# A change to a kernel

A Trainium2 kernel in raw Bass for eight cores. Each change is traced through the code before it is run; then its result is given, and at the end why.

## The inputs

From the reference program:

~~~python
D_MODEL = 2048
BATCH = 1
SEQ = 512
DEPTH = 1
MEM_LEN = 256
N_HEADS_A = 8
N_KV_A = 2
HEAD_DIM_A = 128
ATTN_WIDTH = N_HEADS_A * HEAD_DIM_A
KV_WIDTH = N_KV_A * HEAD_DIM_A
IDX_HEADS = 16
IDX_DIM = 64
TOPK_MAX = 256
BLOCK_Q = 128
REL_BUCKETS = 32
REL_MAX_DIST = 128
SSM_WIDTH = D_MODEL // 4
SSM_GROUP = 16
SSM_GROUPS = SSM_WIDTH // SSM_GROUP
SSM_STATE = 64
X_HEADS = 4
X_HEAD_DIM = 128
X_WIDTH = X_HEADS * X_HEAD_DIM
D_FF = (11 * D_MODEL) // 4
CONV_WIDTH = 3
EPS = 1e-6
IN_SPLITS = (ATTN_WIDTH, KV_WIDTH, KV_WIDTH, IDX_HEADS * IDX_DIM, IDX_DIM, IDX_HEADS, SSM_WIDTH, D_MODEL, D_MODEL)
IN_COLS = sum(IN_SPLITS)
kernel_name = "hybrid_dsa_s5_gated_block"
~~~

The reference program's inputs, by name, type and shape, before any split over the cores:

~~~text
x: float32 [1, 512, 2048]
mem: float32 [1, 256, 2048]
rel_bias: float32 [32, 8]
norm_mix: float32 [1, 2048]
w_in: float32 [1, 2048, 7248]
ssm_lambda_re: float32 [1, 32, 64]
ssm_lambda_im: float32 [1, 32, 64]
ssm_log_dt: float32 [1, 32]
ssm_b_re: float32 [1, 32, 64, 16]
ssm_b_im: float32 [1, 32, 64, 16]
ssm_c_re: float32 [1, 32, 16, 64]
ssm_c_im: float32 [1, 32, 16, 64]
ssm_d: float32 [1, 32, 16]
ssm_w_glu: float32 [1, 512, 512]
ssm_b_glu: float32 [1, 512]
w_branch_a: float32 [1, 1024, 2048]
w_branch_b: float32 [1, 512, 2048]
w_out: float32 [1, 2048, 2048]
norm_cross: float32 [1, 2048]
norm_mem: float32 [1, 2048]
w_cross_q: float32 [1, 2048, 512]
w_cross_kv: float32 [1, 2048, 1024]
w_cross_o: float32 [1, 512, 2048]
norm_ffn: float32 [1, 2048]
w_up: float32 [1, 2048, 11264]
ffn_conv_w: float32 [1, 3, 11264]
ffn_conv_b: float32 [1, 11264]
w_down: float32 [1, 5632, 2048]
norm_final: float32 [2048]
~~~

## The kernel

This version passes the check below. Parts that the changes do not touch are left out, as marked.

~~~python
from contextlib import ExitStack
import numpy as np
import concourse.bass as bass
from concourse import mybir
F32 = mybir.dt.float32
F32R = mybir.dt.float32r
ALU = mybir.AluOpType
ACT = mybir.ActivationFunctionType
AX_X = mybir.AxisListType.X
CORES = 8
P = 128
D = 2048
T = 512
KD = D // P
M = 256
MT = M // P
HEADS, KVH, DH = 8, 2, 128
# ... lines 18 to 21 left out
SB = SSM // P
GROUPS, GC, GP = 32, 16, 64
ST = GROUPS * GP // P
XH = 4
DFF = 11 * D // 4
FB = DFF // P
# ... lines 28 to 32 left out
OWN = T // CORES
HALO = 2
WIN = OWN + HALO
FIRST = T - WIN
G = 4
S = 32
SETS = 3
START = [HALO, HALO + S, 0]
LATEST = max(START)
HALF_P = P // 2
PER_BANK = 6
PARTS = [range(j * PER_BANK, min((j + 1) * PER_BANK, KD)) for j in range(3)]
# ... lines 45 to 58 left out
WIDE = 2048
SPLIT = WIDE // 2
RING = 7
QUARTER = KD // 4
INPUTS_AT = 3
UP_PASSES = DFF // (2 * T)
HALF = DFF - UP_PASSES * 2 * T
ENTRIES = 2 * FB
PARAMS = [("g_mix", KD), ("lam_re", ST), ("lam_im", ST), ("log_dt", ST), ("ident", P), ("same_token", P),
          ("g_cross", KD), ("g_mem", KD), ("g_ffn", KD), ("b_glu", SB), ("d_skip", SB), ("halo_on", 1),
          ("pick", G * G), ("conv_b", ENTRIES), ("conv_w", 3 * ENTRIES), ("causal", T)]
PCOL, NPARAM = {}, 0
for _name, _n in PARAMS:
# ... lines 72 to 84 stand in the diff
for _u, (_name, _n) in enumerate(STREAM):
    UNITS.setdefault(_name, []).append(_u)
    SIZES.append(_n)
    OFFSETS.append(_at)
    _at += _n * P
AT = {n: us[0] for n, us in UNITS.items()}
END = {n: us[-1] + 1 for n, us in UNITS.items()}
S5_SLOTS, LATE_SLOTS, MEM_SLOTS = 5, 3, 2
X_SLOT = RING
FIRST_S5 = X_SLOT + 1
# ... lines 95 to 122 stand in the diff
    with ctx:
        def sb(name, shape, dtype=F32):
            return ctx.enter_context(nc.sbuf_tensor(name, [P] + list(shape), dtype))
        def sb_parts(name, shape):
            with nc.sbuf_tensor(name, [P] + list(shape), F32) as plain:
                pass
            return plain, sb(name + "_parts", shape, F32R)
        ring, ring_parts = sb_parts("ring", [RING, WIDE])
# ... lines 131 to 135 left out
        def carve(area, *shapes):
            at, views = 0, []
# ... lines 138 to 143 left out
        late, late_parts = sb_parts("late", [KD * T])
# ... lines 145 to 149 left out
        s_in = sb("s_in", [SB, P])
# ... lines 151 to 161 left out
        bb_re, bb_im, cc, bbt, pw, pw_t, cs, bu, spin, s5t, lo, vsum, hi, xs = carve(s5_area, *shapes)
        ends = sb("ends", [2, SB, PRE])
        state = sb("state", [2, 4, SB])
        y_in = sb("y_in", [SB, WIN])
        y = sb("y", [SB, WIN])
        gel = sb("gel", [SB, WIN])
# ... lines 168 to 170 left out
        sig_b, sig_a = (a.rearrange("p s c -> p (s c)")[:, 0:KD * WIN].rearrange("p (k t) -> p k t", k=KD) for a in (rows, rows_x))
# ... lines 172 to 179 left out
        oc_rows, oc_t, squares = carve(rest, [SETS * P], [SETS * P], [T])
        mem_raw, mem_parts = (a[:, 0:mem_places].rearrange("p (b n k m) -> p b n k m", b=3, n=2, k=QUARTER)
                              for a in (x_area, x_area_parts))
        kct = x_area[:, MEM_SLOTS * WIDE:MEM_SLOTS * WIDE + XH * M].rearrange("p (h m) -> p h m", h=XH)
# ... lines 184 to 186 left out
        bias = vt[:, :, :].rearrange("p t c -> p (t c)").rearrange("p (j c) -> p j c", j=KVH)
        values = rows[:, 0:KVH, :].rearrange("p j t -> p (j t)")
        chain = [bu[:, :, :, :].rearrange("p n j t -> p (n j t)"), vsum[:, :, :, :, :].rearrange("p n j m c -> p (n j m c)")]
        s_last = score[:, :]
        res = s_rows
# ... lines 192 to 195 left out
        mem_norm = sb("mem_norm", [M + MT])
# ... lines 197 to 201 left out
        act_z = acc[:, :, :].rearrange("p s (k t) -> p s k t", k=KD)
        act_x = rows_x.rearrange("p s (k t) -> p s k t", k=KD)
# ... lines 204 to 206 left out
        hidden, newest = carve(x_area[:, MEM_SLOTS * WIDE:], [FB, OWN], [2 * T])
        taps = [relu[:, :, :].rearrange("p a c -> p (a c)"), window[:, :, :].rearrange("p k t -> p (k t)"), newest]
        gate = kit
        padded, = carve(rest, [16, WIN])
        gfin = norm[:, 0:T]
        bank = [ctx.enter_context(nc.psum_tensor(f"bank{i}", [P, T], F32)) for i in range(8)]
        left, right = bank[0:3], bank[3:6]
        s_bank = bank[0:4]
# ... lines 215 to 222 stand in the diff
                sems[name] = ctx.enter_context(nc.semaphore(name))
            return sems[name]
        def col(name, i=0, rows_=slice(0, P)):
            a = PCOL[name][0] + i
            return par[rows_, a:a + 1]
# ... lines 228 to 235 left out
        def query_moves(heads, src):
            own = src[:, :, HALO:WIN].rearrange("p h (s t) -> p h s t", t=S)
            return ((qt[:, 0:2, heads, :].rearrange("p s h t -> p h s t"), own), (qt[:, 2, heads, :], src[:, :, 0:S]))
        def part(a, j):
            return a[:, PARTS[j].start:PARTS[j].stop, :]
        def memory_keys(h):
# ... lines 242 to 255 stand in the diff
            if s < sets - 1:
                eng.wait_ge(sem(f"{name}_set"), s + 1)
            else:
                used(eng, name)
        def high(u, n=SPLIT):
            return ring_parts[:, SLOT[u], SPLIT:SPLIT + n]
        def low(u, n=SPLIT):
            return ring_parts[:, SLOT[u], 0:n]
        block = ctx.enter_context(nc.Block())
        @block.tensor
        def _(pe):
# ... lines 267 to 279 stand in the diff
                pe.wait_ge(sem("w_lo"), SPLITS.index(u) + 1)
                return high(u), low(u)
            def three(out_, l, r, start, stop):
# ... lines 283 to 293 stand in the diff
                        for g in range(G):
                            at = (k % per * G + g) * width
                            ins = mm(banks[n][S * g:S * (g + 1), 0:width], lhs(s, k), w[:, at:at + width],
                                     k == 0, k == tiles - 1)
                        if k == tiles - 1 and s != sets[-1]:
                            ins.then_inc(sem(f"{name}_set"), 1)
                    if k % per == per - 1:
                        ins.then_inc(sem("units_done"), 1)
# ... lines 302 to 308 left out
            def feature_unit(name, k, rhs, banks, ready=lambda j: None):
                units = len(UNITS[name])
                w = need(UNITS[name][k])
                for j, blocks in enumerate(PARTS):
                    if k == 0:
                        ready(j)
                    for b in blocks:
                        at = (b - blocks.start) * WIN
# ... lines 317 to 322 left out
                ins.then_inc(sem("units_done"), 1)
# ... lines 324 to 333 left out
            def s5_turn(q):
                def job():
                    pe.wait_ge(sem("powers_ready"), q + 1)
                    for n in range(2):
                        turn(f"powers{q}{n}", pw[:, n, :, :].rearrange("p j t -> p (j t)"), SB)
                return job
            def s5_past(q):
                def job():
                    pe.wait_ge(sem("s_kept"), QT)
                    for n in range(2):
                        copied(pe, f"powers{q}{n}")
                        b = fill(f"past{q}{n}")
                        for j in range(SB):
                            at = j * P + q * 2 * GC
                            ins = mm(b[:, j * PRE * 2 * GC:(j + 1) * PRE * 2 * GC], pw_t[:, n, j, :],
                                     s_rows[:, :, at:at + 2 * GC], True, True)
                        ended(ins, f"past{q}{n}")
                return job
            def s5_drive(q):
                def job():
                    copied(pe, "s_in")
                    r = slice(2 * GC * q, 2 * GC * (q + 1))
                    for n in range(2):
                        copied(pe, ("b_re", "b_im")[n])
                        b = fill(f"drive{q}{n}")
                        for j in range(SB):
# ... lines 360 to 365 stand in the diff
                    b = fill(f"y{q}")
                    r = slice(2 * GC * q, 2 * GC * (q + 1))
                    for j in range(SB):
                        for n in range(2):
                            ins = mm(b[r, j * WIN:(j + 1) * WIN], cc[:, n, j * SB + q, :], xs[:, n, j, :], n == 0, n == 1)
                    ended(ins, f"y{q}")
                return job
            def dots(s, r):
                def job():
                    for j in range(len(PARTS)):
                        pe.wait_ge(sem(f"q_kept{j}"), QUERY_MOVES[j])
                    pe.wait_ge(sem("index_keys"), 16)
                    b = fill(f"dots{s}{r}")
                    for g in range(G):
                        ins = mm(b[S * g:S * (g + 1), :], qi[:, r * G + g, START[s]:START[s] + S], kit[:, :], True, True)
                    ended(ins, f"dots{s}{r}")
# ... lines 382 to 388 left out
            def spread_mask(s):
                def job():
                    pe.wait_ge(sem("mask_done"), 1)
                    b = fill(f"mask{s}")
                    r = slice(S * s, S * (s + 1))
                    ended(mm(b[:, :], same_token[r, :], mask[r, :], True, True), f"mask{s}")
                return job
            TILES = [(kv, s) for s in range(SETS) for kv in range(KVH)]
            def logits(n):
                def job():
                    kv, s = TILES[n]
                    b = fill(f"logits{n}")
                    ended(mm(b[:, :], qt[:, s, kv * G:(kv + 1) * G, :].rearrange("p h t -> p (h t)"), kt[:, kv, :], True, True), f"logits{n}")
                return job
            def turn_prob(n):
                def job():
                    kv, s = TILES[n]
                    pe.wait_ge(sem("exp_done"), n + 1)
                    turn(f"prob{n}", biasm[:, kv * SETS + s, :], QT)
                return job
            def weigh(n):
                def job():
                    kv, s = TILES[n]
                    copied(pe, f"prob{n}")
                    b = fill(f"attn{n}")
                    for j in range(QT):
                        ins = mm(b[:, 0:P], prob_t[:, n % 2, j * P:(j + 1) * P], vt[:, j, kv * P:(kv + 1) * P],
                                 j == 0, j == QT - 1)
                    ended(ins, f"attn{n}")
                return job
            def mem_norms():
                pe.wait_ge(sem("mem_sq_read"), 4)
                b = fill("mem_norm")
                mm(b[:, 0:M], ones[:, :], mem_sum, True, True)
                for t in range(MT):
                    ins = mm(b[:, M + t:M + t + 1], mem_sum[:, t * P:(t + 1) * P], ones[:, 0:1], True, True)
                ended(ins, "mem_norm")
# ... lines 426 to 434 left out
                ins.then_inc(sem("units_done"), 1)
# ... lines 436 to 445 left out
                ins.then_inc(sem("units_done"), 1)
# ... lines 447 to 461 left out
            for u in range(KD // 2):
# ... lines 463 to 469 left out
                ins.then_inc(sem("units_done"), 1)
# ... lines 471 to 504 left out
            for k in range(KD):
# ... lines 506 to 508 left out
                for job in ga_jobs.get(k, ()):
                    job()
            def gb_ready(j):
                if j == 0:
                    pe.wait_ge(sem("q_kept2"), QUERY_MOVES[2])
# ... lines 514 to 529 stand in the diff
                    if k == 0 and h % 2 == 0:
# ... lines 531 to 565 stand in the diff
                    turn(f"{name}{s}", src[:, s, :], 4)
                def ready(s):
                    if s == 0:
                        turn_set(0)
                        turn_set(1)
                    if s == 1:
                        turn_set(2)
# ... lines 573 to 584 stand in the diff
                if s % 2 == 0:
                    b = fill(f"cross_logits{s // 2}")
                for h in range(XH):
                    at = s * P + h * S
# ... lines 589 to 600 left out
            for s in range(SETS):
                for t in range(MT):
                    for h in range(XH):
                        at = t * P + h * S
                        ins = mm(b[S * h:S * (h + 1), s * P:(s + 1) * P], xprob_t[:, s, at:at + S],
# ... lines 606 to 612 stand in the diff
                    for s in range(SETS):
                        pe.wait_ge(sem(f"up_rows{s}"), p - 1)
                if p == 0:
                    pe.wait_ge(sem("cq_rows"), SETS)
# ... lines 617 to 623 stand in the diff
                pe.wait_ge(sem(f"up_rows{s}"), UP_PASSES)
# ... lines 625 to 631 stand in the diff
        def _(sp):
            def load(u):
                n = SIZES[u]
                src = bass.AP(tensor=wstream.tensor, offset=OFFSETS[u], ap=[[n, P], [1, n]])
                sp.dma_start(slots[SLOT[u]][:, 0:n], src).then_inc(sem(f"raw{SLOT[u]}"), 16)
            for k in range(KD):
                sp.dma_start(xg[:, k, :], xt[:, k, :]).then_inc(sem(f"x_in{k}"), 16)
                if k % 2 == 0 and k // 2 < RING:
                    load(k // 2)
                if k == INPUTS_AT:
                    sp.dma_start(par[:, EARLY:], params[:, EARLY:]).then_inc(sem("params_in"), 16)
            for u in LOADS:
                if BEFORE[u] is not None:
                    sp.wait_ge(sem("units_done"), BEFORE[u] + 1)
                elif SLOT[u] == X_SLOT:
                    used(sp, "values")
                elif SLOT[u] == FIRST_S5:
                    sp.wait_ge(sem("gelu_done"), 1)
                elif SLOT[u] == FIRST_LATE:
                    sp.wait_ge(sem("heads_turned"), KVH * SETS)
# ... lines 652 to 658 stand in the diff
                sp.dma_start(out[:, s, :], rows[:, s, :]).then_inc(sem("out_stored"), 16)
            sp.wait_ge(sem("out_stored"), 32)
        @block.vector
        def _(dve):
# ... lines 663 to 667 left out
            def mult(out_, a, b):
                return nc.vector.tensor_tensor(out_, a, b, ALU.mult)
# ... lines 670 to 676 left out
            def inverse_root(y_, v, t, done, count):
# ... lines 678 to 684 left out
                dve.wait_ge(sem(done), count)
# ... lines 686 to 690 left out
            def split_low(u):
                n = SIZES[u]
                dve.wait_ge(sem("w_hi"), SPLITS.index(u) + 1)
                nc.vector.tensor_tensor(low(u, n), slots[SLOT[u]][:, 0:n], high(u, n).bitcast(F32), ALU.subtract).then_inc(
                    sem("w_lo"), 1)
# ... lines 696 to 786 left out
            read(nc.vector.tensor_copy(s_in[:, :, :], b[:, :].rearrange("p (j t) -> p j t", j=SB)), "s_in")
# ... lines 788 to 830 left out
            def scan(q):
                dve.wait_ge(sem("past_done"), q + 1)
                for j in range(SB):
                    mag = s5p[:, 18, SB * j + q:SB * j + q + 1].to_broadcast([P, P])
                    for n, (z, w) in enumerate(((s1, re), (s2, im))):
                        go(nc.vector.tensor_tensor_scan(z[:, j, :], mag, w[:, j, :], state[:, q % 2, n, j:j + 1], ALU.mult, ALU.add))
                gone()
# ... lines 838 to 851 left out
            def keep_y(q):
                b = filled(dve, f"y{q}")
                r = slice(2 * GC * q, 2 * GC * (q + 1))
                dve.wait_ge(sem("skip_ready"), 1)
                read(plus(y[r, :, :], b[r, 0:SB * WIN].rearrange("p (j t) -> p j t", j=SB), y_in[r, :, :]), f"y{q}")
# ... lines 857 to 949 left out
            for s in range(SETS):
# ... lines 951 to 955 left out
                plus(biasm[:, s, 0:T - d], bias[:, 0, d:], b[:, 0:T - d]).then_inc(sem("masked"), 1)
                read(plus(biasm[:, SETS + s, 0:T - d], bias[:, 1, d:], b[:, 0:T - d]), f"mask{s}")
            TILES = [(kv, s) for s in range(SETS) for kv in range(KVH)]
            def shift(n):
# ... lines 960 to 970 left out
            def normalise(n):
                dve.wait_ge(sem("exp_done"), n + 1)
                step(nc.vector.reciprocal(small[:, 40 + n:41 + n], small[:, 32 + n:33 + n]))
                kv, s = TILES[n]
                b = filled(dve, f"attn{n}")
                read(nc.vector.tensor_scalar(head_out[:, n % 2, :], b[:, 0:P], small[:, 40 + n:41 + n], None, ALU.mult), f"attn{n}")
                copied(dve, f"attn{n}")
                blocks(ya[:, kv * G:(kv + 1) * G, START[s]:START[s] + S],
                       head_out[:, n % 2, :].rearrange("p (b t) -> p b t", t=S)).then_inc(sem("heads_turned"), 1)
                dve.wait_ge(sem("heads_turned"), n + 1)
            def mem_norms():
                b = filled(dve, "mem_norm")
                v, t = mem_chain[:, 0, :], mem_chain[:, 1, :]
                read(nc.vector.tensor_scalar(v, b[:, 0:M + MT], 1.0 / D, EPS, ALU.mult, ALU.add), "mem_norm")
                copied(dve, "mem_norm")
                inverse_root(mem_norm[:, :], v, t, "mem_norm_ready", 1)
            def gelu(part):
# ... lines 988 to 994 left out
                else:
                    dve.wait_ge(sem("gelu_mid"), 1)
                    mult(gel[:, :, :], y[:, :, :], gel[:, :, :]).then_inc(sem("gelu_done"), 1)
# ... lines 998 to 1044 stand in the diff
                read(mult(dst[:, s, :, :].rearrange("p (g i) t -> p i g t", g=G), b, by), f"{name}{s}")
# ... lines 1046 to 1056 stand in the diff
                v, t = small[:, 80:83], small[:, 84:87]
                b = filled(dve, name)
                read(nc.vector.tensor_scalar(v, b[:, 0:SETS], 1.0 / D, EPS, ALU.mult, ALU.add), name)
# ... lines 1060 to 1066 stand in the diff
                sem("cq_rows"), 1)
            dve.wait_ge(sem("cq_rows"), SETS)
            blocks(cq_t, cq_rows).then_inc(sem("cq_turned"), 1)
# ... lines 1070 to 1082 left out
            for s in range(SETS):
                ins = nc.vector.tensor_scalar(oc_rows[:, s * P:(s + 1) * P], b[:, s * P:(s + 1) * P], small[:, 60 + s:61 + s], None,
                                              ALU.mult)
                if s == SETS - 1:
                    read(ins, "cross_out")
                else:
# ... lines 1089 to 1095 stand in the diff
                n = 4 if p < UP_PASSES else 2
                w = n * P
                e = 16 * p
                banks = (left, right)[p % 2]
                dve.wait_ge(sem("up_set"), 2 * p + 2)
                nc.vector.tensor_scalar(rows[:, 1, 0:w], banks[1][:, 0:w], small[:, 93:94], None, ALU.mult).then_inc(
# ... lines 1102 to 1105 left out
                for s in (2, 0, 1):
                    dve.wait_ge(sem(f"up_rows{s}"), p + 1)
                    blocks(padded[:, 0:f, START[s]:START[s] + S], rows[:, s, 0:w].rearrange("p (f t) -> p f t", t=S)).then_inc(
# ... lines 1109 to 1132 left out
        def _(act):
# ... lines 1134 to 1140 left out
            def split_high(u):
                n = SIZES[u]
                act.wait_ge(sem(f"raw{SLOT[u]}"), 16 * USE[u])
                copy(high(u, n), slots[SLOT[u]][:, 0:n]).then_inc(sem("w_hi"), 1)
# ... lines 1145 to 1153 left out
            def s5_inputs():
                for dst, src in ((b_raw[:, 0, :], b_re), (b_raw[:, 1, :], b_im),
                                 (cc[:, 0, :, :].rearrange("p j c -> p (j c)"), c_re),
                                 (cc[:, 1, :, :].rearrange("p j c -> p (j c)"), c_im), (rel_sb, rel), (onehot_sb, onehot)):
                    act.dma_start(dst, src).then_inc(sem("s5_in"), 16)
# ... lines 1159 to 1184 left out
            def s5_drive(q):
                for n in range(2):
                    b = filled(act, f"drive{q}{n}")
                    if q:
                        act.wait_ge(sem("states_ready"), q)
                    read(copy(bu[:, n, :, :], b[:, :].rearrange("p (j t) -> p j t", j=SB)), f"drive{q}{n}")
# ... lines 1191 to 1221 left out
            for dst, src in query_moves(slice(0, PER_BANK), features_of(q_bank, 0)):
                copy(dst, src).then_inc(sem("q_kept0"), 1)
            set_used(act, "q", 2)
            f = features_of(q_bank, 2)
            for h in range(2):
                r = slice(h * ID, (h + 1) * ID)
                copy(qi[r, HEADS + h:IH:2, :], f[r, :, :]).then_inc(sem("q_kept2"), 1)
# ... lines 1229 to 1242 left out
            for i in range(3):
                act.dma_start(mem_raw[:, i, 1, :, :], memt[:, QUARTER * i:QUARTER * (i + 1), :]).then_inc(sem(f"mem_in{i}"), 16)
            for j in range(len(PARTS)):
                set_used(act, "ga", j)
                nc.scalar.activation(part(sig_a, j), features_of(ga_bank, j), ACT.Sigmoid).then_inc(sem("gate_a_done"), 1)
            def mem_square(i):
                act.wait_ge(sem(f"mem_in{i}"), 16)
                if i:
                    act.wait_ge(sem("mem_sq_read"), i)
                else:
                    act.wait_ge(sem("weighed"), SETS * G)
                nc.scalar.activation(mem_sq[:, :, :].rearrange("p a b -> p (a b)"),
                                     mem_raw[:, i % 3, 1, :, :].rearrange("p k m -> p (k m)"), ACT.Square).then_inc(
                    sem("mem_sq_done"), 1)
            def mem_high(i):
                for k in range(QUARTER):
                    ins = copy(mem_parts[:, i % 3, 0, k, :], mem_raw[:, i % 3, 1, k, :], col("g_mem", QUARTER * i + k))
                ins.then_inc(sem("mem_hi_done"), 1)
# ... lines 1261 to 1266 left out
            def exp(n):
                kv, s = TILES[n]
                tile = biasm[:, kv * SETS + s, :]
                act.wait_ge(sem("shifted"), n + 1)
                nc.scalar.activation(tile, tile, ACT.Exp, bias=small[:, 24 + n:25 + n],
                                     accum_out=small[:, 32 + n:33 + n]).then_inc(sem("exp_done"), 1)
            def keep_prob(n):
                b = filled(act, f"prob{n}")
                if n >= 2:
                    filled(act, f"attn{n - 2}")
                read(copy(prob_t[:, n % 2, :], b[:, :]), f"prob{n}")
            def gelu(_):
# ... lines 1279 to 1322 stand in the diff
                    if first + s:
                        act.wait_ge(sem("row_squares"), first + s)
                    nc.scalar.activation(squares, res[:, s, :], ACT.Square, accum_out=small[:, 64 + s:65 + s]).then_inc(
# ... lines 1326 to 1329 left out
            for s in (0, 2):
                set_used(act, "cq", s)
                copy(cq_rows[:, s * P:(s + 1) * P], left[s][:, 0:P], small[:, 88 + s:89 + s]).then_inc(sem("cq_rows"), 1)
            for s in range(SETS):
                b = filled(act, f"cross_logits{s // 2}")
                act.wait_ge(sem("cross_max"), s // 2 + 1)
                ins = nc.scalar.activation(xprob[:, s, :], b[:, s % 2 * M:(s % 2 + 1) * M], ACT.Exp, scale=QS,
                                           bias=small[:, 52 + s:53 + s], accum_out=small[:, 56 + s:57 + s])
# ... lines 1338 to 1347 left out
            for p in range(UP_PASSES + 1):
# ... lines 1349 to 1351 left out
                banks = (left, right)[p % 2]
                for s in (0, 2):
                    if s == 0:
                        act.wait_ge(sem("up_set"), 2 * p + 1)
                    else:
                        act.wait_ge(sem("units_done"), AT["up"] + (KD * (p + 1) if p < UP_PASSES else KD * p + KD // 2))
                    if p:
                        act.wait_ge(sem("up_turned"), SETS * p)
                    copy(rows[:, s, 0:w], banks[s][:, 0:w], small[:, 92 + s:93 + s]).then_inc(sem(f"up_rows{s}"), 1)
# ... lines 1361 to 1534 left out
        first, n = 2 * T * p, (2 * T if p < UP_PASSES else HALF) // G
# ... lines 1536 to 1548 left out
    q, k, v, qi, ki, wi, s, ga, gb = np.split(w_in, cuts[:-1], axis=1)
    up = w_up[:, up_columns()]
    entries = entry_columns()
    hidden = np.concatenate([entries[:, 16 * p:16 * p + (8 if p < UP_PASSES else 4)] for p in range(UP_PASSES + 1)], axis=1)
    down = w_down[hidden.T.reshape(-1)]
    arrays = {"s": tiles(s, 2), "keys": tiles(np.concatenate([ki, wi, k], axis=1), 2), "values": tiles(v, 2),
              "q": tiles(np.concatenate([q, qi], axis=1), 1), "ga": tiles(ga, 1), "gb": tiles(gb, 1), "m": tiles(w_kv, 1),
              "wa": tiles(w_a[rows_of_heads(HEADS)], 1), "glu": tiles(w_glu, 4), "wb": tiles(w_b, 1), "wo": tiles(w_out, 1),
              "cq": tiles(w_q[:, by_quarters(XH, DH)], 4), "co": tiles(w_o[rows_of_heads(XH)], 1), "down": tiles(down, 1)}
    units = {name: list(a) for name, a in arrays.items()}
    units["up"] = [a for p in range(UP_PASSES) for a in tiles(up[:, p * WIDE:(p + 1) * WIDE], 1)]
    units["up"] += list(tiles(up[:, UP_PASSES * WIDE:], 2))
# ... lines 1561 to 1565 left out
    sets = np.stack([x[a:a + S] for a in START])
# ... lines 1567 to 1569 left out
    key = np.arange(T)
# ... lines 1571 to 1632 left out
~~~

## The check

Each version is built for the chip and then run in the instruction-level simulator with its race detector on. The run must end, and the outputs must be finite and agree with the reference within bounds. A version can fail by a data race, a semaphore race, a deadlock, NaN or inf, wrong values, a read of memory that it has not written, or a refusal by the build. The simulator fills memory that was never written with NaN and refuses most reads of bytes that still belong to an earlier tile. The race detector takes semaphore waits and drains, with what follows from them, as order. Queue order serves between TensorE's matmuls and transposes, except in the row-tile case below; on another engine it does not order a compute instruction's write after an earlier compute instruction's read, whatever the distance. It also counts as data races, when nothing orders them, two engines on one PSUM bank and 32-partition quadrant, reads included; two matmuls from different row tiles of one tiling mode into one bank and quadrant; and two Pool instructions in which different Q7 cores both read or both write the same 16 partitions, the cores being counted from each operand's start partition. A wait on an engine's compute instruction covers its earlier compute instructions. Most reads of SBUF or PSUM bytes last written under another tensor's name are refused, padding included.

## Change 1, to the kernel above

~~~diff
--- before.py
+++ after.py
@@ -72,13 +72,19 @@
     PCOL[_name] = (NPARAM, _n)
     NPARAM += _n
 EARLY = PCOL["ident"][0]
+M_FIRST, M_LAST = 4, 3
 STREAM = [("s", SPLIT)] * (KD // 2)
 for _ in range(KD // 2):
     STREAM += [("keys", 2 * KEYS), ("q", WIDE), ("q", WIDE)]
 for _ in range(KD // 2):
     STREAM += [("values", 2 * KVH * P), ("ga", WIDE), ("ga", WIDE)]
-STREAM += ([("gb", WIDE)] * KD + [("m", SPLIT)] * KD
-           + [("wa", WIDE)] * HEADS + [("glu", WIDE)] + [("wb", WIDE)] * SB + [("wo", WIDE)] * KD
+STREAM += [("gb", WIDE)] * KD + [("m", SPLIT)] * M_FIRST
+for _ in range(HEADS // 2):
+    STREAM += [("wa", WIDE)] * 2 + [("m", SPLIT)]
+STREAM += [("glu", WIDE)] + [("m", SPLIT)] * 2 + ([("wb", WIDE)] * 2 + [("m", SPLIT)]) * (SB // 2) + [("m", SPLIT)]
+for _ in range(M_LAST):
+    STREAM += [("wo", WIDE)] * 2 + [("m", SPLIT)]
+STREAM += ([("wo", WIDE)] * (KD - 2 * M_LAST)
            + [("cq", WIDE)] * 4 + [("co", WIDE)] * XH + [("up", WIDE)] * (UP_PASSES * KD + KD // 2) + [("down", WIDE)] * FB)
 UNITS, SIZES, OFFSETS = {}, [], []
 _at = 0
@@ -95,28 +101,26 @@
 FIRST_LATE = FIRST_S5 + S5_SLOTS
 FIRST_MEM = FIRST_LATE + LATE_SLOTS
 SLOTS = FIRST_MEM + MEM_SLOTS
-MEM_RING = 5
 def open_slots(u):
-    name = STREAM[u][0]
-    if u < AT["m"]:
-        return range(RING + 1 if u >= END["values"] + RING else RING)
-    if name == "m":
-        return range(MEM_RING)
-    x_slot = [X_SLOT] if u < AT["up"] + KD else []
-    if u < END["m"] + AHEAD:
-        return list(range(MEM_RING, RING)) + x_slot
-    return list(range(FIRST_S5, SLOTS)) + list(range(RING)) + x_slot
-AHEAD = RING + 1 - MEM_RING
-SLOT, USE, BEFORE, _last = [], [], [], {}
-for _u in range(len(STREAM)):
+    ring = list(range(RING))
+    if u < END["gb"]:
+        return ring + [X_SLOT] if u >= END["values"] + RING else ring
+    if STREAM[u][0] == "m":
+        return ring
+    late = list(range(FIRST_LATE, FIRST_MEM)) if u >= AT["wa"] + RING + 1 else []
+    s5 = list(range(FIRST_S5, FIRST_LATE)) if u >= AT["glu"] + RING + 1 + LATE_SLOTS else []
+    mem = list(range(FIRST_MEM, SLOTS)) if u >= END["m"] + FIRST_MEM else []
+    return late + s5 + mem + ring + ([X_SLOT] if u < AT["up"] + KD else [])
+M_AHEAD = 2.5
+ORDER = sorted(range(len(STREAM)), key=lambda u: u - M_AHEAD if STREAM[u][0] == "m" else u)
+SLOT, USE, BEFORE, _last = {}, {}, {}, {}
+for _u in ORDER:
     _slot = min(open_slots(_u), key=lambda s: _last.get(s, -1))
-    SLOT.append(_slot)
-    USE.append(SLOT.count(_slot))
-    BEFORE.append(_last.get(_slot))
+    SLOT[_u] = _slot
+    USE[_u] = list(SLOT.values()).count(_slot)
+    BEFORE[_u] = _last.get(_slot)
     _last[_slot] = _u
-_early = list(range(AT["m"], AT["m"] + MEM_RING)) + list(range(END["m"], END["m"] + AHEAD))
-LOADS = list(range(RING, AT["m"])) + sorted(_early, key=lambda u: BEFORE[u])
-LOADS += [u for u in range(RING, len(STREAM)) if u not in LOADS]
+LOADS = ORDER[RING:]
 SPLITS = [u for u, (n, _) in enumerate(STREAM) if n in ("s", "keys", "values", "m")]
 def layer(nc, wstream, xt, memt, params, xrows, gfinal, b_re, b_im, c_re, c_im, rel, onehot, strips, out):
     ctx = ExitStack()
@@ -215,8 +219,9 @@
         keys_bank, q_bank = [bank[4], bank[5], bank[3]], [bank[2], bank[1], bank[0]]
         values_bank, ga_bank = [bank[4], bank[5]], [bank[3], bank[2], bank[1]]
         gb_bank = [bank[0], bank[4], bank[5]]
-        mk_bank, mv_bank = [bank[3], bank[2]], [bank[1], bank[0]]
-        wa_bank, glu_bank, wb_bank = [bank[4], bank[5], bank[3]], bank[2], [bank[1], bank[0], bank[2]]
+        mk_bank, mv_bank = [bank[3], bank[2]], [bank[1], bank[6]]
+        wa_bank, wb_bank, wo_bank = [bank[0], bank[4], bank[5]], [bank[0], bank[4], bank[5]], [bank[0], bank[4], bank[5]]
+        glu_bank = bank[7]
         sems = {}
         def sem(name):
             if name not in sems:
@@ -242,14 +247,14 @@
             return mk_bank[h // 2][:, h % 2 * M:(h % 2 + 1) * M]
         fills = {}
         def filled(eng, name):
-            n = fills[name]
-            eng.wait_ge(sem(f"side_done{n % 2}"), n // 2 + 1)
-            return bank[6 + n % 2]
+            b, n = fills[name]
+            eng.wait_ge(sem(f"side_done{b}"), n + 1)
+            return bank[6 + b]
         def read(ins, name):
-            return ins.then_inc(sem(f"side_read{fills[name] % 2}"), 1)
+            return ins.then_inc(sem(f"side_read{fills[name][0]}"), 1)
         def copied(eng, name):
-            n = fills[name]
-            eng.wait_ge(sem(f"side_read{n % 2}"), n // 2 + 1)
+            b, n = fills[name]
+            eng.wait_ge(sem(f"side_read{b}"), n + 1)
         def used(eng, name):
             eng.wait_ge(sem("units_done"), END[name])
         def set_used(eng, name, s, sets=SETS):
@@ -267,13 +272,19 @@
             def need(u):
                 pe.wait_ge(sem(f"raw{SLOT[u]}"), 16 * USE[u])
                 return slots[SLOT[u]]
+            places = [0, 1]
+            filled_so_far = [0, 0]
             def fill(name):
-                n = fills[name] = len(fills)
-                if n >= 2:
-                    pe.wait_ge(sem(f"side_read{n % 2}"), n // 2)
-                return bank[6 + n % 2]
+                b = places.pop(0)
+                places.append(b)
+                n = filled_so_far[b]
+                filled_so_far[b] += 1
+                fills[name] = (b, n)
+                if n:
+                    pe.wait_ge(sem(f"side_read{b}"), n)
+                return bank[6 + b]
             def ended(ins, name):
-                ins.then_inc(sem(f"side_done{fills[name] % 2}"), 1)
+                ins.then_inc(sem(f"side_done{fills[name][0]}"), 1)
             def mm(out_, lhs, rhs, start, stop):
                 return nc.tensor.matmul(out_, lhs, rhs, start=start, stop=stop)
             def need_parts(u):
@@ -283,11 +294,11 @@
                 mm(out_, l[0], r[0], start, False)
                 mm(out_, l[0], r[1], False, False)
                 return mm(out_, l[1], r[0], False, stop)
-            def run(name, first, units, per, width, lhs, banks, sets=range(SETS), side={}, ready=lambda s: None):
-                tiles = units * per
+            def run(name, units, per, width, lhs, banks, sets=range(SETS), side={}, ready=lambda s: None):
+                tiles = len(units) * per
                 for k in range(tiles):
                     if k % per == 0:
-                        w = need(first + k // per)
+                        w = need(units[k // per])
                     for n, s in enumerate(sets):
                         if k == 0:
                             ready(s)
@@ -360,6 +371,12 @@
                             ins = mm(b[:, j * P:(j + 1) * P], bbt[r, n, j, :], s_in[r, j, :], True, True)
                         ended(ins, f"drive{q}{n}")
                 return job
+            def s5_drive_half(q, n):
+                r = slice(2 * GC * q, 2 * GC * (q + 1))
+                b = fill(f"drive{q}{n}")
+                for j in range(SB):
+                    ins = mm(b[:, j * P:(j + 1) * P], bbt[r, n, j, :], s_in[r, j, :], True, True)
+                ended(ins, f"drive{q}{n}")
             def s5_out(q):
                 def job():
                     pe.wait_ge(sem("states_ready"), q + 1)
@@ -514,16 +531,15 @@
                 else:
                     pe.wait_ge(sem("values_kept"), j)
             gb_jobs = {1: [spread_mask(0), spread_mask(1)], 2: [spread_mask(2)], 3: [turn_values, logits(0)], 4: [logits(1)],
-                       6: [turn_prob(0), logits(2)], 8: [turn_prob(1), weigh(0)], 9: [logits(3)], 10: [turn_prob(2), weigh(1)],
-                       11: [s5_out(1)], 12: [s5_drive(2)], 13: [logits(4)], 14: [turn_prob(3)], 15: [weigh(2)]}
+                       5: [turn_prob(0), logits(2)], 6: [turn_prob(1), weigh(0)], 7: [logits(3)], 8: [turn_prob(2), weigh(1)],
+                       9: [logits(4)], 10: [turn_prob(3), weigh(2)], 11: [s5_out(1), s5_drive(2)], 12: [logits(5)],
+                       13: [turn_prob(4), weigh(3)], 14: [turn_prob(5)], 15: [weigh(4)]}
             for k in range(KD):
                 feature_unit("gb", k, window_at, gb_bank, gb_ready)
                 for job in gb_jobs.get(k, ()):
                     job()
-            jobs = {0: [logits(5)], 1: [turn_prob(4)], 2: [weigh(3)], 4: [turn_prob(5)], 6: [weigh(4)], 8: [weigh(5)],
-                    9: [s5_out(2)], 10: [s5_drive(3)], 20: [s5_out(3)], 28: [mem_norms]}
-            for k in range(KD):
-                w = need_parts(AT["m"] + k)
+            def memory_unit(k):
+                w = need_parts(UNITS["m"][k])
                 pe.wait_ge(sem("mem_lo_done"), k // QUARTER + 1)
                 part_ = [mem_parts[:, k // QUARTER % 3, n, k % QUARTER, :] for n in range(2)]
                 for h in range(XH):
@@ -531,35 +547,50 @@
                         pe.wait_ge(sem("gate_a_done"), h // 2 + 1)
                     three(memory_keys(h), [a[:, h * P:(h + 1) * P] for a in w], part_, k == 0 and h % 2 == 0,
                           k == KD - 1 and h % 2 == 1)
-                for job in jobs.get(2 * k, ()):
-                    job()
                 for t in range(MT):
-                    if k == 0:
-                        pe.wait_ge(sem(("gate_a_done", "gate_b_done")[t]), (len(PARTS), 1)[t])
+                    if k == 0 and t == 0:
+                        pe.wait_ge(sem("gate_a_done"), len(PARTS))
+                    if k == 0 and t == 1:
+                        pe.wait_ge(sem("side_read0"), filled_so_far[0])
+                        places.remove(0)
                     ins = three(mv_bank[t][:, :], [a[:, t * P:(t + 1) * P] for a in part_],
                                 [a[:, XH * P:2 * XH * P] for a in w], k == 0, k == KD - 1)
                 ins.then_inc(sem("units_done"), 1)
-                for job in jobs.get(2 * k + 1, ()):
-                    job()
+            memory_unit(0)
+            weigh(5)()
+            memory_unit(1)
+            s5_out(2)()
+            memory_unit(2)
+            s5_drive_half(3, 0)
+            memory_unit(3)
+            s5_drive_half(3, 1)
             def wa_ready(j):
                 pe.wait_ge(sem("gate_b_done"), len(PARTS))
                 pe.wait_ge(sem("heads_turned"), KVH * SETS)
-                if j == 2:
-                    pe.wait_ge(sem("mem_keys"), 2)
             for k in range(HEADS):
                 feature_unit("wa", k, lambda i: ya[:, i, :], wa_bank, wa_ready)
+                if k % 2 == 1:
+                    memory_unit(M_FIRST + k // 2)
+                if k == 5:
+                    s5_out(3)()
             pe.wait_ge(sem("gelu_done"), 1)
-            pe.wait_ge(sem("mem_keys"), XH)
             w = need(AT["glu"])
+            pe.wait_ge(sem("side_read1"), filled_so_far[1])
             for blk in range(SB):
                 for k in range(SB):
                     at = k * SSM + blk * P
                     ins = mm(glu_bank[:, blk * WIN:(blk + 1) * WIN], w[:, at:at + P], gel[:, k, :], k == 0, k == SB - 1)
             ins.then_inc(sem("units_done"), 1)
-            pe.wait_ge(sem("glu_done"), 1)
-            pe.wait_ge(sem("mem_values"), MT)
+            memory_unit(8)
+            memory_unit(9)
+            def wb_ready(j):
+                pe.wait_ge(sem("glu_done"), 1)
+                pe.wait_ge(sem("a_gated"), len(PARTS))
             for k in range(SB):
-                feature_unit("wb", k, lambda i: y[:, i, :], wb_bank)
+                feature_unit("wb", k, lambda i: y[:, i, :], wb_bank, wb_ready)
+                if k % 2 == 1:
+                    memory_unit(10 + k // 2)
+            memory_unit(12)
             def turned_rows(name, src, sem_name, count):
                 def turn_set(s):
                     pe.wait_ge(sem(sem_name), count + s + 1)
@@ -573,12 +604,16 @@
                     copied(pe, f"{name}{s}")
                 return ready
             pe.wait_ge(sem("merged"), len(PARTS))
-            run("wo", AT["wo"], KD, 1, T, lambda s, k: sig_b[:, k, START[s]:START[s] + S], right)
+            run("wo", UNITS["wo"], 1, T, lambda s, k: sig_b[:, k, START[s]:START[s] + S], wo_bank,
+                side={1: [lambda: memory_unit(13)], 3: [lambda: memory_unit(14), mem_norms], 5: [lambda: memory_unit(15)]})
             def next_norm(name, n):
                 pe.wait_ge(sem("row_squares"), n)
                 b = fill(name)
                 ended(mm(b[:, 0:SETS], same_token, small[:, 64:64 + SETS], True, True), name)
-            run("cq", AT["cq"], 4, 4, P, lambda s, k: act_x[:, s, k, :], left, ready=turned_rows("cross", res, "res_ready", 0),
+            pe.wait_ge(sem("mem_keys"), XH)
+            pe.wait_ge(sem("mem_values"), MT)
+            places.insert(0, 0)
+            run("cq", UNITS["cq"], 4, P, lambda s, k: act_x[:, s, k, :], left, ready=turned_rows("cross", res, "res_ready", 0),
                 side={0: [lambda: next_norm("cross_norm", SETS)]})
             pe.wait_ge(sem("cq_turned"), 1)
             for s in range(SETS):
@@ -606,7 +641,7 @@
                                  vct[:, t, h * P:(h + 1) * P], t == 0, t == MT - 1)
             ended(ins, "cross_out")
             pe.wait_ge(sem("oc_turned"), 1)
-            run("co", AT["co"], XH, 1, T, lambda s, k: oc_t[:, s * P + k * S:s * P + (k + 1) * S], right)
+            run("co", UNITS["co"], 1, T, lambda s, k: oc_t[:, s * P + k * S:s * P + (k + 1) * S], right)
             for p in range(UP_PASSES + 1):
                 side = {} if p else {0: [lambda: next_norm("ffn_norm", 2 * SETS)]}
                 if p >= 2:
@@ -617,7 +652,7 @@
                 if p == 1:
                     pe.wait_ge(sem("res_ready"), 2 * SETS)
                 whole_pass = p < UP_PASSES
-                run("up", AT["up"] + p * KD, KD if whole_pass else KD // 2, 1 if whole_pass else 2, T if whole_pass else T // 2,
+                run("up", UNITS["up"][p * KD:(p + 1) * KD], 1 if whole_pass else 2, T if whole_pass else T // 2,
                     lambda s, k: act_z[:, s, k, :], (left, right)[p % 2], side=side,
                     ready=(lambda s: None) if p else turned_rows("ffn", res, "res_ready", SETS))
             for s in range(SETS):
@@ -625,7 +660,7 @@
             def hidden_ready(p):
                 return lambda: pe.wait_ge(sem("hidden_ready"), p + 1)
             hidden_ready(UP_PASSES - 1)()
-            run("down", AT["down"], FB, 1, T, lambda s, k: hidden[:, k, s * S:(s + 1) * S], left, sets=range(2),
+            run("down", UNITS["down"], 1, T, lambda s, k: hidden[:, k, s * S:(s + 1) * S], left, sets=range(2),
                 side={FB - HALF // P - 1: [hidden_ready(UP_PASSES)]})
             next_norm("final_norm", 2 * SETS + 2)
         @block.sync
@@ -652,7 +687,8 @@
                 elif SLOT[u] == FIRST_MEM:
                     used(sp, "m")
                 load(u)
-                if u == AT["m"] + QUARTER + MEM_RING - 1:
+                if u == UNITS["m"][QUARTER - 1] + RING + 1:
+                    sp.wait_ge(sem("units_done"), UNITS["m"][QUARTER - 1] + 1)
                     sp.dma_start(mem_raw[:, 0, 1, :, :], memt[:, 3 * QUARTER:, :]).then_inc(sem("mem_in3"), 16)
             for s in range(2):
                 sp.wait_ge(sem("scaled"), s + 1)
@@ -998,47 +1034,70 @@
             def memory(i):
                 mem_squares(i)
                 mem_low(i)
+            def split_memory(k):
+                split_low(UNITS["m"][k])
             shift(0)
             shift(1)
             unturn(1)
-            memory(0)
             shift(2)
+            normalise(0)
             scan(1)
-            normalise(0)
-            turn_back(1)
             shift(3)
             normalise(1)
+            turn_back(1)
+            shift(4)
+            memory(0)
+            normalise(2)
             keep_y(1)
-            shift(4)
-            split_low(AT["m"])
-            normalise(2)
-            split_low(AT["m"] + 1)
-            split_low(AT["m"] + 2)
-            jobs = {0: [(shift, 5)], 1: [(memory, 1)], 2: [(unturn, 2)], 3: [(scan, 2)], 4: [(normalise, 3)], 5: [(turn_back, 2)], 6: [(normalise, 4)],
-                    8: [(normalise, 5)], 9: [(keep_y, 2)], 10: [(memory, 2)], 12: [(mem_squares, 3)], 13: [(mem_low, 3)], 14: [(unturn, 3)],
-                    16: [(scan, 3)], 18: [(turn_back, 3)], 20: [(keep_y, 3)], 21: [(gelu, 0)], 22: [(gelu, 1)]}
-            for n in range(2 * KD):
-                if n % 2 == 0 and 2 < n // 2 + 2 < KD:
-                    split_low(AT["m"] + n // 2 + 2)
-                for job, i in jobs.get(n, ()):
-                    job(i)
-            mem_norms()
-            used(dve, "m")
-            for h in range(XH):
-                mult(kct[:, h, :], memory_keys(h), mem_norm[:, 0:M]).then_inc(sem("mem_keys"), 1)
-            dve.wait_ge(sem("gelu_done"), 1)
-            dve.wait_ge(sem("glu_sig"), SB)
-            mult(y[:, :, :], gel[:, :, :], y_in[:, :, :]).then_inc(sem("glu_done"), 1)
+            shift(5)
+            normalise(3)
+            unturn(2)
+            normalise(4)
+            split_memory(0)
+            scan(2)
+            split_memory(1)
+            normalise(5)
+            turn_back(2)
+            split_memory(2)
+            split_memory(3)
+            memory(1)
+            keep_y(2)
+            split_memory(4)
+            unturn(3)
+            split_memory(5)
+            scan(3)
+            split_memory(6)
+            turn_back(3)
+            split_memory(7)
+            keep_y(3)
+            gelu(0)
+            memory(2)
+            gelu(1)
+            split_memory(8)
+            split_memory(9)
             for j in range(len(PARTS)):
                 set_used(dve, "wa", j)
                 dve.wait_ge(sem("gate_a_done"), j + 1)
                 mult(part(sig_a, j), features_of(wa_bank, j), part(sig_a, j)).then_inc(sem("a_gated"), 1)
+            dve.wait_ge(sem("gelu_done"), 1)
+            dve.wait_ge(sem("glu_sig"), SB)
+            mult(y[:, :, :], gel[:, :, :], y_in[:, :, :]).then_inc(sem("glu_done"), 1)
+            split_memory(10)
+            split_memory(11)
+            memory(3)
+            split_memory(12)
             dve.wait_ge(sem("a_gated"), len(PARTS))
             for j in range(len(PARTS)):
                 set_used(dve, "wb", j)
                 dve.wait_ge(sem("gate_b_done"), j + 1)
                 step(mult(part(sig_b, j), features_of(wb_bank, j), part(sig_b, j)))
                 plus(part(sig_b, j), part(sig_a, j), part(sig_b, j)).then_inc(sem("merged"), 1)
+            for k in range(13, KD):
+                split_memory(k)
+            mem_norms()
+            used(dve, "m")
+            for h in range(XH):
+                mult(kct[:, h, :], memory_keys(h), mem_norm[:, 0:M]).then_inc(sem("mem_keys"), 1)
             def features(name, s, dst, gain):
                 b = filled(dve, f"{name}{s}")[:, :].rearrange("p (i g t) -> p i g t", i=4, g=G)
                 by = whole(gain).rearrange("p (g i) -> p i g", g=G).unsqueeze(3).to_broadcast([P, 4, G, S])
@@ -1046,11 +1105,11 @@
             def add_row(unit, banks, s, sets=SETS):
                 set_used(dve, unit, s, sets)
                 plus(res[:, s, :], res[:, s, :], banks[s][:, :]).then_inc(sem("res_ready"), 1)
-            def add_rows(unit, name, dst, gain):
-                add_row(unit, right, 0)
-                add_row(unit, right, 1)
+            def add_rows(unit, banks, name, dst, gain):
+                add_row(unit, banks, 0)
+                add_row(unit, banks, 1)
                 features(name, 0, dst, gain)
-                add_row(unit, right, 2)
+                add_row(unit, banks, 2)
                 features(name, 1, dst, gain)
                 features(name, 2, dst, gain)
             def row_norm(name, dst, count):
@@ -1060,7 +1119,7 @@
                 copied(dve, name)
                 inverse_root(dst, v, t, "row_norm", count)
             dve.wait_ge(sem("res_in"), 16)
-            add_rows("wo", "cross", act_x, "g_cross")
+            add_rows("wo", wo_bank, "cross", act_x, "g_cross")
             row_norm("cross_norm", small[:, 88:91], 1)
             set_used(dve, "cq", 1)
             nc.vector.tensor_scalar(cq_rows[:, P:2 * P], left[1][:, 0:P], small[:, 89:90], None, ALU.mult).then_inc(
@@ -1089,7 +1148,7 @@
                     step(ins)
             copied(dve, "cross_out")
             blocks(oc_t, oc_rows).then_inc(sem("oc_turned"), 1)
-            add_rows("co", "ffn", act_z, "g_ffn")
+            add_rows("co", right, "ffn", act_z, "g_ffn")
             row_norm("ffn_norm", small[:, 92:95], 2)
             mult(small[:, 94:95], small[:, 94:95], col("halo_on")).then_inc(sem("halo_masked"), 1)
             for p in range(UP_PASSES + 1):
@@ -1279,44 +1338,56 @@
                 act.wait_ge(sem("gelu_in"), 1)
                 t = spin[:, 0, :, 0:WIN]
                 nc.scalar.activation(gel[:, :, :], t, ACT.Sigmoid, scale=GELU_C).then_inc(sem("gelu_mid"), 1)
+            def split_memory(k):
+                split_high(UNITS["m"][k])
+            def memory(i):
+                mem_square(i)
+                mem_high(i)
             exp(0)
             exp(1)
             act.dma_start(res[:, :, :], xrows).then_inc(sem("res_in"), 16)
             keep_prob(0)
-            mem_square(0)
-            mem_high(0)
             exp(2)
             keep_prob(1)
             exp(3)
+            memory(0)
             keep_prob(2)
-            split_high(AT["m"])
-            s5_drive(2)
             exp(4)
             keep_prob(3)
-            for u in range(1, 3):
-                split_high(AT["m"] + u)
+            s5_drive(2)
+            exp(5)
+            keep_prob(4)
+            keep_prob(5)
+            memory(1)
             for j in range(len(PARTS)):
                 set_used(act, "gb", j)
                 nc.scalar.activation(part(sig_b, j), features_of(gb_bank, j), ACT.Sigmoid).then_inc(sem("gate_b_done"), 1)
-            act.wait_ge(sem("gate_b_done"), len(PARTS))
+            for k in range(3):
+                split_memory(k)
             act.dma_start(gfin, gfinal).then_inc(sem("gfin_in"), 16)
-            turns = {0: [(exp, 5), (mem_square, 1), (mem_high, 1)], 1: [(keep_prob, 4)], 4: [(keep_prob, 5)],
-                     9: [(mem_square, 2), (mem_high, 2)], 10: [(s5_drive, 3)], 11: [(mem_square, 3)],
-                     12: [(mem_high, 3)], 21: [(gelu, 0)]}
-            for n in range(2 * KD):
-                if n % 2 == 0 and n // 2 + 3 < KD:
-                    split_high(AT["m"] + n // 2 + 3)
-                for job, i in turns.get(n, ()):
-                    job(i)
+            split_memory(3)
+            s5_drive(3)
+            split_memory(4)
+            memory(2)
+            for k in range(5, 8):
+                split_memory(k)
+            gelu(0)
+            split_memory(8)
+            split_memory(9)
+            used(act, "glu")
+            for j in range(SB):
+                nc.scalar.activation(y_in[:, j, :], glu_bank[:, j * WIN:(j + 1) * WIN], ACT.Sigmoid,
+                                     bias=col("b_glu", j)).then_inc(sem("glu_sig"), 1)
+            split_memory(10)
+            split_memory(11)
+            memory(3)
+            for k in range(12, KD):
+                split_memory(k)
             root(mem_norm[:, :])
             used(act, "m")
             act.wait_ge(sem("mem_norm_ready"), 1)
             for t in range(MT):
                 copy(vct[:, t, :], mv_bank[t][:, :], mem_norm[:, M + t:M + t + 1]).then_inc(sem("mem_values"), 1)
-            used(act, "glu")
-            for j in range(SB):
-                nc.scalar.activation(y_in[:, j, :], glu_bank[:, j * WIN:(j + 1) * WIN], ACT.Sigmoid,
-                                     bias=col("b_glu", j)).then_inc(sem("glu_sig"), 1)
             def row_squares(first, sets=range(SETS)):
                 for s in sets:
                     act.wait_ge(sem("res_ready"), first + s + 1)
~~~

### Trace

1. The hunks in order.
   - The stream interleaves "m" units among wa, glu, wb and wo.
   - The slot allocator follows `ORDER`, where m units are keyed 2.5 earlier. SLOT, USE and BEFORE become dicts.
   - The mv, wa, wb, wo and glu banks move.
   - `fills` stores (bank, count), and `places` lists the open side banks.
   - `run` takes unit lists.
   - `s5_drive_half` is new, and the gb jobs are re-timed.
   - `memory_unit` is spread over the wa, glu, wb and wo phases.
   - The mem_in3 DMA gets an explicit wait.
   - The DVE and ACT job orders are rewritten. ACT's own wait on gate_b_done before the `gfin` DMA goes.

2. Does PE consume units in stream order? Offsets from AT["m"]: m 0-3; wa 4,5; m 6; wa 7,8; m 9; wa 10,11; m 12; wa 13,14; m 15; glu 16; m 17,18; wb 19,20; m 21; wb 22,23; m 24; m 25; wo 26,27; m 28; wo 29,30; m 31; wo 32,33; m 34; wo 35-44. The m count is 4+4+2+2+1+3 = 16. PE runs memory_unit 0-3, one after each odd wa k, then glu, 8 and 9, one after each odd wb k, 12, and then sides 1, 3, 5 of wo. The order matches if `run` calls its sides after unit k; that line is left out. The counts `END[name]` and BEFORE+1 therefore stay meaningful.

3. Can the loader block? Near the start of m, ORDER is m0, gb -2, m1, gb -1, m2, m3, m6, wa 4, wa 5, m9, 7, 8, m12, 10, 11, m15, 13, 14, 17, 18, 16. Eight slots hold about -10..-3. So m0 replaces about -10, m3 about -5, wa 5 about -2, m12 unit 2, and m15 unit 5. Each waited unit, and everything PE needs to reach it, is loaded earlier. `USE` counts in ORDER, which is also the issue order per raw semaphore. ORDER[:7] is 0..6, the seven initial loads.

4. Special slots. Late opens at offset 12, and its first user is wa 13 in FIRST_LATE, which waits heads_turned 6. That needs weigh(5), after m0, and normalise(5), after split 1; neither needs unit 13. Late is full after 13, 14, 16. S5 opens at 27 with FIRST_S5 first and waits gelu_done, reached before glu. Mem opens at offset 51 and waits used "m". Ties at -1 take the list order, so the guarded slot always comes first. High and low halves only touch ring slots, because m gets `ring`.

5. Side banks in gb. The fills alternate, so each waits for the read two fills earlier. logits(4) waits prob2's read; ACT does memory(0) first, and that needs mem_in0 and "weighed" only. s5_out(1) waits prob3's read, after exp(4), after shift(4): DVE reaches it after turn_back(1). drive20 waits normalise(2), which follows DVE memory(0), whose ACT half is already issued. drive21 waits keep_y(1), next on DVE. logits(5) waits ACT s5_drive(2), with states_ready 2 already given. turn_prob(4) needs exp_done 5. weigh(3) waits shift(5). turn_prob(5) waits keep_prob(4) and exp(5), and weigh(4) waits normalise(3). No cycle.

6. Bank 6 is handed to mv_bank[1]. `pe.wait_ge(sem("side_read0"), filled_so_far[0])` waits for every earlier read. normalise(4) and keep_prob(5) both precede the splits that PE's first unit needs. Later fills, up to glu, use bank 7 only: weigh(5), y2, drive30, drive31, y3.
   - y2 needs turn_back(2), after normalise(5) and split 1.
   - drive30 waits keep_y(2), after split 3 and memory(1). ACT splits 3 before s5_drive(3), so this is live.
   - drive31 waits ACT's read of drive30.
   - y3 needs states_ready 4 after split 6, and ACT reaches split 6 after memory(2), gated by DVE memory(1).

7. The dropped waits in `s5_drive_half`: copied "s_in", "b_re" and "b_im" were already waited for on PE by the earlier `s5_drive` jobs, and those counts are monotone.

8. glu in bank 7. PE waits `side_read1` for all fills so far, so keep_y(3) is done. The next fill there is mem_norm. Its fill wait knows nothing of ACT's sigmoid reads. What orders them? `wb_ready` waits glu_done, which DVE raises after glu_sig reaches SB. Ordered.

9. The other banks.
   - wa on 0, 4, 5 waits gate_b_done 3. wb waits a_gated 3, and wo waits merged 3.
   - mk on 3, 2 and mv[0] on 1 wait gate_a_done 1, 2, 3.
   - cq on 0, 1, 2 waits mem_keys 4 and mem_values 2, plus res_ready 2 through `turn_set` for bank 0.
   - co on 3, 4, 5 has mem_keys, and res_ready 3 from `turn_set(2)`.
   - `places.insert(0, 0)` comes after mem_values, so bank 6 is free.
   - Memory groups stay open while other banks run. The Trainium skill's PSUM page says first_mm clears only its own bank, and no other group starts in banks 1, 2, 3, 6 meanwhile.

10. The mem buffers. mem_in3 overwrites mem_raw[0,1], the low part of quarter 0. The new wait is units_done m[3]+1, after units 0-3. Loop trips: mem_square(i) waits mem_sq_read i; units 4-7 wait mem_lo_done 2; 8-11 wait 3 (DVE memory(2) precedes split 8); 12 waits 4 (memory(3) precedes split 12). ACT memory(3) sits after the glu sigmoids, and DVE's after glu_done, so neither blocks the other.

11. The tail. DVE splits 13-15, then runs mem_norms; PE fills mem_norm at wo 3, with mem_sq_read 4 already there. ACT splits 12-15 before `root(mem_norm[:, :])`. DVE writes mem_keys before add_rows, after used "m", reached at wo 5. `kct` overlaps the third mem quarter, and that wait covers PE's reads.

12. S5 reuse: keep_y(1) precedes turn_back(2), and keep_y(2) precedes turn_back(3), so xs is not overwritten under s5_out. bu waits states_ready.

13. ACT's removed wait. `gfin = norm[:, 0:T]` is now written by a DMA without waiting for the gb sigmoids. The sigmoids read banks and write sig_b in rows. set_used for "gb" waits PE's last gb unit, and PE had waited on ACT reads as late as keep_prob(4). So earlier ACT users of norm are ordered by that chain. Of ACT's compute, only keep_prob(5), memory(1), the sigmoids and the splits stay open, and none names norm.

14. Does memory(3), now later, meet a late-slot or S5 load through mem_sq or mem_sum? Their definitions are left out. The "weighed" wait and the 4·256 = 1024 size point to relu, [2, T], which `taps` keeps in use during the up phase while late slots still hold weights. So a clash looks unlikely.

15. Weighing. No printed line gives a cycle, an unordered bank or a missing writer. The riskiest new access is mem_norm's fill of bank 7 after glu, closed by `pe.wait_ge(sem("glu_done"), 1)` in wb_ready. What remains is aliasing in unseen carvings, with a data race as the alternative. The forecast is a pass.

Verdict before the run: it passes the check (chance of passing: 75 in 100).

### Result

The version passed the check. It also gave the right result on a Trainium2 chip.

## Why change 1 passed

A near version failed with a semaphore race:

~~~text
SemaphoreRace: PE (I-3024) increments semaphore 103:units_done from 88 to 89 and is not ordered after DVE (I-6778)'s wait for it >= 87, which can be met by PE (I-2984) (incremented it to 87) and also by this update: on hardware the wait may pass after either.
~~~

From that version to this one:

~~~diff
--- before.py
+++ after.py
@@ -222,4 +222,5 @@
         mk_bank, mv_bank = [bank[3], bank[2]], [bank[1], bank[6]]
         wa_bank, wb_bank, wo_bank = [bank[0], bank[4], bank[5]], [bank[0], bank[4], bank[5]], [bank[0], bank[4], bank[5]]
+        glu_bank = bank[7]
         sems = {}
         def sem(name):
@@ -575,11 +576,10 @@
             pe.wait_ge(sem("gelu_done"), 1)
             w = need(AT["glu"])
-            b = fill("glu")
+            pe.wait_ge(sem("side_read1"), filled_so_far[1])
             for blk in range(SB):
                 for k in range(SB):
                     at = k * SSM + blk * P
-                    ins = mm(b[:, blk * WIN:(blk + 1) * WIN], w[:, at:at + P], gel[:, k, :], k == 0, k == SB - 1)
-            ended(ins, "glu")
-            pe.sem_inc(sem("units_done"), 1)
+                    ins = mm(glu_bank[:, blk * WIN:(blk + 1) * WIN], w[:, at:at + P], gel[:, k, :], k == 0, k == SB - 1)
+            ins.then_inc(sem("units_done"), 1)
             memory_unit(8)
             memory_unit(9)
@@ -1081,6 +1081,5 @@
                 mult(part(sig_a, j), features_of(wa_bank, j), part(sig_a, j)).then_inc(sem("a_gated"), 1)
             dve.wait_ge(sem("gelu_done"), 1)
-            copied(dve, "glu")
-            dve.wait_ge(sem("glu_sig"), SB - 1)
+            dve.wait_ge(sem("glu_sig"), SB)
             mult(y[:, :, :], gel[:, :, :], y_in[:, :, :]).then_inc(sem("glu_done"), 1)
             split_memory(10)
@@ -1376,11 +1375,8 @@
             split_memory(8)
             split_memory(9)
-            b = filled(act, "glu")
+            used(act, "glu")
             for j in range(SB):
-                ins = nc.scalar.activation(y_in[:, j, :], b[:, j * WIN:(j + 1) * WIN], ACT.Sigmoid, bias=col("b_glu", j))
-                if j < SB - 1:
-                    ins.then_inc(sem("glu_sig"), 1)
-                else:
-                    read(ins, "glu")
+                nc.scalar.activation(y_in[:, j, :], glu_bank[:, j * WIN:(j + 1) * WIN], ACT.Sigmoid,
+                                     bias=col("b_glu", j)).then_inc(sem("glu_sig"), 1)
             split_memory(10)
             split_memory(11)
~~~

The glu unit breaks most easily. Its side bank counts through `side_done`/`side_read`, while the loader and `used` need a count in `units_done`. The passing version puts that count on the last glu matmul, `ins.then_inc(sem("units_done"), 1)`. It orders bank 7 by `pe.wait_ge(sem("side_read1"), filled_so_far[1])` before the glu writes. `wb_ready`'s wait on `glu_done` orders ACT's reads before `mem_norm` refills the bank.

The near version spent the matmul's increment on `ended(ins, "glu")` and issued `pe.sem_inc(sem("units_done"), 1)` separately. Recounted, 8 + 24 + 24 + 16 = 72 units precede the first m unit. The last wa unit gives count 87, the next m unit 88, glu 89. So the message's 88 to 89 matches the glu increment, and DVE's wait for 87 is `set_used(dve, "wa", j)` at its last set, which calls `used` and so waits for `END["wa"]`, 87.

The PSUM page states that a sequencer instruction's increment waits only for dispatch, and that an update on the matmul fires at completion. The loose increment could therefore stand in for an unfinished wa unit, and DVE could read wa banks early. That harm is inferred and not run on a chip. Matmuls complete in program order (TensorE page), so the attached increments cannot swap.

The trace in hindsight. The forecast was right. Step 8 decided the glu bank: the `side_read1` wait before it and `glu_done` after it; both hold. Step 2 recounts correctly (16 m units, glu at offset 16), but it took `END[name]` and BEFORE+1 as meaningful from order alone. It never asked whether glu's increment rides on a matmul, which is the point the near version fails. Step 14 (place of mem_sq, relu's size) rested on left-out lines and a guess; step 2's call of the sides inside `run` was also unseen. The pass settles these doubts for the check, and the chip run gave the right result.

To carry over. When a matmul group moves to a bank with its own counters, check that every increment of the shared progress count still rides on the group's last matmul, not on a separate sequencer increment that is ordered neither after the earlier waits on that count nor after the increments they counted. Then check what orders the bank's readers before its next fill.
